# A change to a kernel

A Trainium2 kernel in raw Bass. Each change is traced through the code before it is run; then its result is given, and at the end why.

## The inputs

From the reference program:

~~~python
D_MODEL = 1024
BATCH = 1
SEQ = 256
DEPTH = 2
EPS = 1e-6
ROPE_THETA = 10000.0
MIX_WIDTH = 1024
RET_HEADS = 4
RET_HEAD_DIM = 128
RET_WIDTH = RET_HEADS * RET_HEAD_DIM
RET_CHUNK = 128
HGRN_HEADS = 4
HGRN_DK = 128
HGRN_DV = 128
HGRN_WIDTH = HGRN_HEADS * HGRN_DK
HGRN_CHUNK = 64
AB_IN = 4 * RET_WIDTH + 4 * HGRN_WIDTH
SB_HEADS = 4
SB_HEAD_DIM = 128
SB_WIDTH = SB_HEADS * SB_HEAD_DIM
DIFF_HEADS = 4
DIFF_QK_DIM = 64
DIFF_V_DIM = 128
DIFF_WIDTH = DIFF_HEADS * DIFF_V_DIM
CD_IN = 3 * SB_WIDTH + 3 * DIFF_WIDTH
Q_BLOCK = 128
N_GROUPS = 4
EXPERTS_PER_GROUP = 8
N_EXPERTS = N_GROUPS * EXPERTS_PER_GROUP
TOP_K = 2
EXPERT_FF = 512
ROW_BLOCK = 256
kernel_name = "hybrid_ret_hgrn2_stickbreak_diffattn_hiermoe"
F32 = jnp.float32
~~~

The reference program's inputs, by name, type and shape:

~~~text
x: float32 [1, 256, 1024]
positions: int32 [1, 256]
norm_mix: float32 [2, 1024]
norm_ffn: float32 [2, 1024]
w_in_ab: float32 [1, 1024, 4096]
w_out_ab: float32 [1, 1024, 1024]
ret_gnorm: float32 [1, 4, 128]
hgrn_lb_logits: float32 [3, 512]
hgrn_onorm: float32 [1, 4, 128]
w_in_cd: float32 [1, 1024, 3072]
w_out_cd: float32 [1, 1024, 1024]
diff_qnorm: float32 [1, 64]
diff_knorm: float32 [1, 64]
diff_lam_q1: float32 [1, 64]
diff_lam_k1: float32 [1, 64]
diff_lam_q2: float32 [1, 64]
diff_lam_k2: float32 [1, 64]
diff_subln: float32 [1, 128]
router_group_w: float32 [2, 1024, 4]
router_group_b: float32 [2, 4]
router_expert_w: float32 [2, 1024, 32]
router_expert_b: float32 [2, 32]
w_gate: float32 [2, 32, 1024, 512]
w_up: float32 [2, 32, 1024, 512]
w_down: float32 [2, 32, 512, 1024]
~~~

## The kernel

This version passes the check below. Parts that the changes do not touch are left out, as marked.

~~~python
from contextlib import ExitStack
import math
import numpy as np
import concourse.bass as bass
from concourse import mybir
ALU = mybir.AluOpType
ACT = mybir.ActivationFunctionType
F32 = mybir.dt.float32
I32 = mybir.dt.int32
AX = mybir.AxisListType.X
P = 128
SEQ = 256
D = 1024
LOG_EXP = "natural_log_exp_and_others"
TC = SEQ // P
KC = D // P
# ... lines 17 to 20 left out
SUB = 16
NSUB = SEQ // SUB
N_GROUPS = 4
PER_GROUP = 8
N_EXPERTS = N_GROUPS * PER_GROUP
FF = 512
FC = FF // P
SLOTS = 64
# ... lines 29 to 35 stand in the diff
UNITS_OUT = 2
UNITS_PAIR = 6
BIG = 1e30
LAM_INIT = 0.8 - 0.6 * math.exp(-0.3 * 1)
TWO_PI_HI = 6.28125
TWO_PI_LO = 2 * math.pi - 6.28125
# ... lines 42 to 46 left out
TRI = 384
# ... lines 48 to 50 left out
def shape_constants():
    p = np.arange(P)[:, None]
    f128, f256 = np.arange(P)[None, :], np.arange(SEQ)[None, :]
    parts = {}
    inv = [1.0 / (np.float32(10000.0) ** (np.arange(0, d, 2, dtype=np.float32) / np.float32(d))) for d in (128, 64)]
    parts["ident"] = (p == f128)
    parts["inv_freq"] = np.broadcast_to(np.concatenate(inv)[None, :], (P, 96))
    parts["before"] = (p < f128)
    parts["from_on"] = (p >= f128)
    parts["ones"] = np.ones((P, SEQ))
    parts["iota"] = np.broadcast_to(np.arange(SLOTS)[None, :], (P, SLOTS))
    parts["falling"] = np.broadcast_to((N_EXPERTS - np.arange(N_EXPERTS))[None, :], (P, N_EXPERTS))
# ... lines 63 to 77 left out
class InTurn:
    def __init__(self, eng, sem, base=0):
        self.eng, self.sem, self.base, self.n = eng, sem, base, 0
    def __call__(self, instruction):
        self.n += 1
        instruction.then_inc(self.sem, 1)
        self.eng.wait_ge(self.sem, self.base + self.n)
def build(nc, t, where, const_width, stop_after=4):
    with ExitStack() as ctx:
        def sb(name, shape, dt=F32):
            return ctx.enter_context(nc.sbuf_tensor(name, shape, dt))
        def sem(name):
            return ctx.enter_context(nc.semaphore(name))
        ring = sb("ring", [P, RING, UNIT])
        consts = sb("consts", [P, const_width])
        x = sb("x", [P, TC, D])
        h = sb("h", [P, TC, KC, P])
        hT = sb("hT", [P, KC, SEQ])
        mixed = sb("mixed", [P, TC, D])
        gain = sb("gain", [P, D])
        small = sb("small", [P, 96])
        pos_i = sb("pos_i", [P, TC], I32)
        rope = sb("rope", [P, 2, TC, 96])
        psum = ctx.enter_context(nc.psum_tensor("psum", [P, 8, 512], F32))
        def const(name):
            return consts[:, where[name][0]:where[name][1]]
        ident, before, from_on = const("ident"), const("before"), const("from_on")
# ... lines 105 to 107 left out
        arena = sb("arena", [P, arena_w])
# ... lines 109 to 138 left out
        xT = part("moe", KC * P, "p (c s) -> p c s", c=KC)
# ... lines 140 to 143 left out
        act_h = part("moe", FF, "p (c s) -> p c s", c=FC)
        actT = part("moe", FC * P, "p (c s) -> p c s", c=FC)
        y_sb = part("moe", D)
        rt = part("moe", 2048)
        rank = part("moe", TC * (N_EXPERTS + 2), "p (c e) -> p c e", c=TC)
        wtab = part("moe", TC * (N_EXPERTS + 2), "p (c e) -> p c e", c=TC)
# ... lines 150 to 155 stand in the diff
        dg = sb("dg", [P, 2, 64])
        dlam = sb("dlam", [P, 4, 64])
        subln = sb("subln", [P, HD])
        over_i = sb("over_i", [P, 2], I32)
        names = ["small_landed", "x_landed", "first_landed", "pos_landed", "lb_landed", "gain_landed", "gain_used", "unit_used", "stored",
                 "act_turn", "dve_turn", "rope_args", "rope_ready", "zeroed", "pos_ready",
                 "squares", "normed", "h_turned", "hT_ready", "lb_in", "lb_exp",
                 "f_sig", "keys_log", "f_ready", "f_log", "cum_ready", "q_sig", "mid_in", "mid_exp", "qe_ready",
                 "ke_ready", "scores_done", "st_ready", "pv_done", "sq_out", "out_used",
                 "roped", "turned", "turned_sb", "val_ready", "gate_sig", "gated", "mix_turned", "mixT_ready",
                 "out_first", "added", "finished", "finished_first",
# ... lines 167 to 173 stand in the diff
        over_landed = {(l, i): sem(f"over{l}_landed{i}") for l in range(2) for i in range(RING)}
        MOE_NAMES = ["sel_ready", "gathered", "xT_ready", "sig_ready", "act_ready",
                     "turned", "actT_ready", "y_ready", "spread_done", "round_done", "added",
                     "turn", "used"]
        M = {l: {n: sem(f"moe{l}_{n}") for n in MOE_NAMES} for l in range(2)}
        block = ctx.enter_context(nc.Block())
# ... lines 180 to 183 left out
        def wait_unit(eng, u):
            eng.wait_ge(landed[u % RING], 16 * (u // RING + 1))
        def and_wait(eng, instruction, signal, value):
            instruction.then_inc(signal, 1)
            eng.wait_ge(signal, value)
        def proj(g):
            return psum[:, 2 * (g % 2):2 * (g % 2) + 2, :]
        def wait_projected(eng, n):
            eng.wait_ge(S["unit_used"], n if n <= UNITS_IN[0] else unit_base(1) + n - UNITS_IN[0])
# ... lines 193 to 197 left out
        def _(sp):
            w_in = (t["w_in_ab"], t["w_in_cd"])
            w_out = (t["w_out_ab"], t["w_out_cd"])
            def load_unit(u, dst_cols, src):
                if u >= RING:
                    sp.wait_ge(S["unit_used"], u - RING + 1)
                sp.dma_start(dst_cols(ring[:, u % RING, :]), src).then_inc(landed[u % RING], 16)
            def pair_units(layer, pair):
                for w, rows in (("w_gate", KC), ("w_up", KC), ("w_down", FC)):
                    for e in range(2):
                        yield t[w][layer, bass.ds(2 * pair + e, 1)].rearrange("a (p c) n -> p (a c n)", c=rows)
            sp.dma_start(x[:, :, :], t["x"].rearrange("b (c p) d -> p (b c) d", p=P)).then_inc(S["x_landed"], 16)
            sp.dma_start(consts[:, 0:FIRST_CONSTS], t["consts"][:, 0:FIRST_CONSTS]).then_inc(S["first_landed"], 16)
            sp.dma_start(gain[:, :], t["norm_mix"][0:1, :].broadcast_to([P, D])).then_inc(S["gain_landed"], 16)
            def load_in(layer, n):
                b = BLOCKS[layer][n]
                src = w_in[layer][0].rearrange("(p c) n -> p c n", c=KC)[:, :, b * 512:(b + 1) * 512]
                load_unit(unit_base(layer) + n, lambda s: s.rearrange("p (c n) -> p c n", c=KC), src)
            load_in(0, 0)
            with nc.allow_non_contiguous_dma("small tables"):
# ... lines 218 to 220 left out
                small_loads = [
                    (consts[:, FIRST_CONSTS:], t["consts"][:, FIRST_CONSTS:]),
                    (retg[:, 0, :], t["ret_gnorm"].rearrange("a h d -> a (h d)").broadcast_to([P, GROUP_W])),
                    (retg[:, 1, :], t["hgrn_onorm"].rearrange("a h d -> a (h d)").broadcast_to([P, GROUP_W])),
                    (dg[:, 0, :], t["diff_qnorm"].broadcast_to([P, 64])),
                    (dg[:, 1, :], t["diff_knorm"].broadcast_to([P, 64])),
                    (dlam[:, 0, :], t["diff_lam_q1"].broadcast_to([P, 64])),
                    (dlam[:, 1, :], t["diff_lam_k1"].broadcast_to([P, 64])),
                    (dlam[:, 2, :], t["diff_lam_q2"].broadcast_to([P, 64])),
                    (dlam[:, 3, :], t["diff_lam_k2"].broadcast_to([P, 64])),
# ... lines 231 to 238 stand in the diff
                    sp.dma_start(dst, src).then_inc(S["small_landed"], 16)
            assert len(small_loads) == N_SMALL
            for layer in range(2):
                base = unit_base(layer)
                for n in range(2 if layer == 0 else 0, UNITS_IN[layer]):
                    load_in(layer, n)
                sp.wait_ge(S["gain_used"], 2 * layer + 1)
                sp.dma_start(gain[:, :], t["norm_ffn"][layer:layer + 1, :].broadcast_to([P, D])).then_inc(S["gain_landed"], 16)
                for n in range(UNITS_OUT):
                    src = w_out[layer][0, 512 * n:512 * (n + 1), :].rearrange("(c p) n -> p c n", p=P)
                    load_unit(base + UNITS_IN[layer] + n, lambda s: s.rearrange("p (c n) -> p c n", c=4), src)
                mb = moe_base(layer)
                with sp.Fori(0, PAIRS) as i:
                    for j, src in enumerate(pair_units(layer, i)):
                        sp.wait_ge(S["unit_used"], i * UNITS_PAIR + (mb + 2 * (j // 2) + 2 - RING))
                        sp.dma_start(ring[:, (mb + j) % RING, :], src).then_inc(landed[(mb + j) % RING], 16)
                sp.wait_ge(S["route_ready"], layer + 1)
                count = sp.value_load(over_i[0:1, layer:layer + 1], min_val=0, max_val=SEQ)
                with sp.If(count > SLOTS):
                    sp.wait_ge(S["unit_used"], mb + UNITS_PAIR * PAIRS)
                    m = M[layer]
                    for j, src in enumerate(pair_units(layer, 0)):
                        sp.dma_start(ring[:, j, :], src).then_inc(over_landed[layer, j], 16)
                    def over_pair(n, pair):
                        for j, src in enumerate(pair_units(layer, pair)):
                            sp.wait_ge(m["used"], (n - 1) * UNITS_PAIR + (2 * (j // 2) + 2))
                            sp.dma_start(ring[:, j, :], src).then_inc(over_landed[layer, j], 16)
# ... lines 266 to 273 left out
                if layer == 0:
                    sp.wait_ge(S["gain_used"], 2)
                    sp.dma_start(gain[:, :], t["norm_mix"][1:2, :].broadcast_to([P, D])).then_inc(S["gain_landed"], 16)
# ... lines 277 to 279 left out
        ACC, GATE, UP, YB = 0, 4, 5, 6
        def wait_pair(eng, layer, rnd, i, units):
            if isinstance(rnd, int):
                eng.wait_ge(S["unit_used"], i * UNITS_PAIR + (moe_base(layer) + units))
            else:
                eng.wait_ge(M[layer]["used"], (rnd - 1) * (PAIRS * UNITS_PAIR) + i * UNITS_PAIR + units)
        def moe_pe(pe, layer, over, rnd):
# ... lines 287 to 289 left out
            def gather():
                for c in range(KC):
                    for tc in range(TC):
                        mm = pe.matmul(psum[:, YB + c // 4, (c % 4) * P:(c % 4 + 1) * P], h[:, tc, c, :],
                                       sel[:, tc, :], start=tc == 0, stop=tc == TC - 1)
                mm.then_inc(m["gathered"], 1)
            def spread_back():
                for tc in range(TC):
                    for n in range(2):
                        mm = pe.matmul(psum[:, ACC + 2 * tc + n, :], spread[:, tc, :],
                                       y_sb[:, 512 * n:512 * (n + 1)], start=False, stop=False,
                                       skip_group_check=True)
                mm.then_inc(m["spread_done"], 1)
# ... lines 303 to 306 left out
                u = mb + j
                pe.wait_ge(landed[u % RING], i * 16 + 16 * (u // RING + 1))
                return ring[:, u % RING, :]
            used = m["used"] if over else S["unit_used"]
            pe.wait_ge(m["y_ready"], 2 * (n17 + 1))
            for b in range(4):
# ... lines 313 to 318 stand in the diff
                for bank, w in ((GATE, 0), (UP, 2)):
                    wa = unit(i, w).rearrange("p (c n) -> p c n", c=KC)
                    wb = unit(i, w + 1).rearrange("p (c n) -> p c n", c=KC)
                    for c in range(KC):
                        pe.matmul(psum[0:SLOTS, bank, :], xT[:, c, 0:SLOTS], wa[:, c, :],
                                       start=c == 0, stop=c == KC - 1)
                        mm = pe.matmul(psum[SLOTS:P, bank, :], xT[:, c, SLOTS:P], wb[:, c, :],
                                       start=c == 0, stop=c == KC - 1)
                    mm.then_inc(used, 2)
# ... lines 328 to 332 left out
                for c in range(FC):
                    pe.transpose(psum[:, GATE, c * P:(c + 1) * P], act_h[:, c, :], ident)
                for tc in range(TC):
                    mm = pe.transpose(psum[:, UP, tc * P:(tc + 1) * P], selw[:, tc, :], ident)
                mm.then_inc(m["turned"], 1)
# ... lines 338 to 341 left out
                for n in range(2):
                    for c in range(FC):
                        pe.matmul(psum[0:SLOTS, YB + n, :], actT[:, c, 0:SLOTS],
                                       wa[:, c, 512 * n:512 * (n + 1)], start=c == 0, stop=c == FC - 1)
                        mm = pe.matmul(psum[SLOTS:P, YB + n, :], actT[:, c, SLOTS:P],
                                       wb[:, c, 512 * n:512 * (n + 1)], start=c == 0, stop=c == FC - 1)
                mm.then_inc(used, 2)
# ... lines 349 to 370 left out
        def moe_dve(dve, layer, over, rnd, after_one_hots=None):
            m = M[layer]
            n17, n16 = rnd * (PAIRS + 1), rnd * PAIRS
            STEPS = 1
            def one_hots(pair):
                for e in range(2):
                    for tc in range(TC):
                        r = nc.vector.tensor_scalar(sel[:, tc, e * SLOTS:(e + 1) * SLOTS], const("iota"),
                                                    rank[:, tc, bass.ds(pair * 2 + e, 1)], None, ALU.is_equal)
                r.then_inc(m["sel_ready"], 1)
            def weighted(pair):
                for e in range(2):
                    for tc in range(TC):
                        r = nc.vector.tensor_scalar(selw[:, tc, e * SLOTS:(e + 1) * SLOTS], const("iota"),
                                                    rank[:, tc, bass.ds(pair * 2 + e, 1)],
                                                    wtab[:, tc, bass.ds(pair * 2 + e, 1)], ALU.is_equal, ALU.mult)
                return r
# ... lines 388 to 408 left out
            for tc in range(TC):
                r = nc.vector.tensor_tensor(x[:, tc, :], x[:, tc, :], flat(psum[:, 2 * tc:2 * tc + 2, :]), ALU.add)
            and_wait(dve, r, m["added"], rnd + 1)
        roots_asked, roots_taken = [], []
        def inverse_root(dve, instruction, turn, col, count):
            assert ROOTS[len(roots_asked)] == (col, count)
            roots_asked.append((col, count))
            instruction.then_inc(S["root_in"], 1)
            dve.wait_ge(S["root_out"], len(roots_asked))
            v, y, z = small[:, col:col + count], small[:, 64:64 + count], small[:, 80:80 + count]
            turn(nc.vector.tensor_tensor(z, y, y, ALU.mult))
            turn(nc.vector.tensor_tensor(z, z, v, ALU.mult))
            turn(nc.vector.tensor_scalar(z, z, -0.5, 1.5, ALU.mult, ALU.add))
            turn(nc.vector.tensor_tensor(v, y, z, ALU.mult))
        def take_root(act, turn):
            col, count = ROOTS[len(roots_taken)]
            roots_taken.append(col)
            act.wait_ge(S["root_in"], len(roots_taken))
# ... lines 427 to 455 stand in the diff
                for c in range(4):
                    mm = pe.transpose(psum[:, c // 2, (c % 2) * SEQ + tc * P:(c % 2) * SEQ + (tc + 1) * P],
                                      mixed[:, tc, (4 * half + c) * P:(4 * half + c + 1) * P], ident)
            mm.then_inc(S["mix_turned"], 1)
        def keep_mixT(half, copy):
# ... lines 461 to 465 left out
        def _(pe):
            def project(layer, n):
# ... lines 468 to 472 left out
                w = ring[:, u % RING, :].rearrange("p (c n) -> p c n", c=KC)
                banks = proj(g)
                if BLOCKS[layer][n] in TURNED[layer]:
                    for m in range(HEADS):
                        for c in range(KC):
                            mm = pe.matmul(banks[:, m // 2, (m % 2) * SEQ:(m % 2 + 1) * SEQ],
                                           w[:, c, m * P:(m + 1) * P], hT[:, c, :], start=c == 0, stop=c == KC - 1)
                else:
                    for tc in range(TC):
                        for c in range(KC):
                            mm = pe.matmul(banks[:, tc, :], hT[:, c, tc * P:(tc + 1) * P], w[:, c, :],
                                           start=c == 0, stop=c == KC - 1)
                mm.then_inc(S["unit_used"], 1)
            def causal(bank, q, k):
                pe.matmul(psum[:, bank, 0:SEQ], k[:, 0:P], q, start=True, stop=True)
                return pe.matmul(psum[:, bank, SEQ:TRI], k[:, P:SEQ], q[:, P:SEQ], start=True, stop=True)
            def attend(bank, hd, s, v):
                cols = slice(hd * HD, (hd + 1) * HD)
                pe.matmul(psum[:, bank, cols], s[:, 0:P], v[:, 0, cols], start=True, stop=True)
                pe.matmul(psum[:, bank + 1, cols], s[:, P:SEQ], v[:, 0, cols], start=True, stop=False)
                mm = pe.matmul(psum[:, bank + 1, cols], s[:, SEQ:TRI], v[:, 1, cols], start=False, stop=True)
                mm.then_inc(S["pv_done"], 1)
            def turn_roped(col):
                for hd in range(HEADS):
                    for tc in range(TC):
                        mm = pe.transpose(psum[:, 6 + hd // 2, (hd % 2) * SEQ + tc * P:(hd % 2) * SEQ + (tc + 1) * P],
                                          mixed[:, tc, col + hd * HD:col + (hd + 1) * HD], ident)
                mm.then_inc(S["turned"], 1)
            def project_out(layer):
                for half in range(2):
# ... lines 503 to 510 left out
                    for tc in range(TC):
                        for c in range(4):
                            for n in range(2):
                                mm = pe.matmul(psum[:, 4 + 2 * tc + n, :], hT[:, 4 * half + c, tc * P:(tc + 1) * P],
                                               w[:, c, 512 * n:512 * (n + 1)], start=half == 0 and c == 0,
                                               stop=half == 1 and c == 3)
                        if half == 1 and tc == 0:
                            mm.then_inc(S["out_first"], 1)
                    mm.then_inc(S["unit_used"], 1)
            def route_and_experts(layer):
# ... lines 521 to 527 stand in the diff
                                       rw[:, layer, c, :], start=c == 0, stop=c == KC - 1)
                mm.then_inc(S["logits_done"], 1)
                pe.wait_ge(S["picked_ready"], layer + 1)
                pe.matmul(psum[:, 5, 0:32], before, picked[:, 0, :], start=True, stop=True)
                pe.matmul(psum[:, 5, 32:64], before, picked[:, 1, :], start=True, stop=False)
                pe.matmul(psum[:, 5, 32:64], ones[:, 0:P], picked[:, 0, :], start=False, stop=True)
                pe.matmul(psum[:, 5, 64:96], ones[:, 0:P], picked[:, 0, :], start=True, stop=False)
                mm = pe.matmul(psum[:, 5, 64:96], ones[:, 0:P], picked[:, 1, :], start=False, stop=True)
                mm.then_inc(S["ranks_done"], 1)
                moe_pe(pe, layer, 0, 0)
                with pe.If(pe.value_load(over_i[0:1, layer:layer + 1], min_val=0, max_val=SEQ) > SLOTS):
# ... lines 539 to 552 left out
            def scores_hgrn(hd):
# ... lines 554 to 556 left out
                for i in range(NSUB):
                    q = q2T[:, hd, i * SUB:(i + 1) * SUB]
                    mm = pe.matmul(psum[:, bank, i * SUB:(i + 1) * SUB], ke0[:, i, :], q, start=True, stop=True)
                    if i >= NSUB // 2:
                        mm = pe.matmul(psum[:, bank, SEQ - P + i * SUB:SEQ - P + (i + 1) * SUB], ke1[:, i - NSUB // 2, :], q,
                                       start=True, stop=True)
                mm.then_inc(S["scores_done"], 1)
# ... lines 564 to 605 left out
            def stick_sums(hd):
# ... lines 607 to 609 left out
                pe.matmul(psum[:, 5, 0:SEQ], from_on, sbl[:, 0:SEQ], start=True, stop=False, skip_group_check=True)
                pe.matmul(psum[:, 5, P:SEQ], ones[:, 0:P], sbl[:, SEQ:TRI], start=False, stop=True, skip_group_check=True)
                mm = pe.matmul(psum[:, 5, SEQ:TRI], from_on, sbl[:, SEQ:TRI], start=True, stop=True, skip_group_check=True)
                mm.then_inc(S["stick_r"], 1)
            def diff_scores(hd):
                if hd >= 1:
                    pe.wait_ge(S["diff_in"], hd)
                for part_ in range(2):
                    rows = slice(64 * part_, 64 * part_ + 64)
                    pe.matmul(psum[:, 6 + part_, 0:P], q2T[rows, hd, 0:P], k2T[rows, hd, 0:P], start=True, stop=True)
                    mm = pe.matmul(psum[:, 6 + part_, P:TRI], q2T[rows, hd, P:SEQ], k2T[rows, hd, :], start=True, stop=True)
                mm.then_inc(S["scores_done"], 1)
            def diff_turn(hd):
# ... lines 623 to 626 left out
                pe.transpose(psum[:, hd % 2, 0:P], a[:, 0:P], ident)
                pe.transpose(psum[:, hd % 2, P:SEQ], a[:, P:SEQ], ident)
                pe.transpose(psum[:, hd % 2, SEQ:TRI], a[:, SEQ:TRI], ident).then_inc(S["diff_turned"], 1)
# ... lines 630 to 666 left out
        def _(act):
            turn = InTurn(act, S["act_turn"])
            def take_over_rounds(layer):
                with act.If(act.value_load(over_i[0:1, layer:layer + 1], min_val=0, max_val=SEQ) > SLOTS):
# ... lines 671 to 675 left out
                act.wait_ge(S["turned"], n)
                nc.scalar.copy(dst.rearrange("p (b a) t -> p b (a t)", b=2), psum[:, 6:8, :]).then_inc(S["turned_sb"], 1)
            def hT_half(n):
                act.wait_ge(S["h_turned"], n + 1)
                keep_hT(0, nc.scalar.copy).then_inc(S["hT_ready"], 1)
            def finish_mixer(layer):
# ... lines 682 to 689 stand in the diff
                act.wait_ge(S["top_diff"], layer + 1)
                nc.scalar.activation(rt[:, 8:10], rt[:, 8:10], ACT.Exp).then_inc(S["top_exp"], 1)
                nc.scalar.preload_act_table(ACT.Sigmoid)
            def keep_values(dst, g, ready):
                wait_projected(act, g + 1)
                nc.scalar.copy(flat(dst), flat(proj(g))).then_inc(S["val_ready"], 1)
                act.wait_ge(S["val_ready"], ready)
# ... lines 697 to 707 stand in the diff
            nc.scalar.activation(tmp, flat(proj(0)), ACT.Sigmoid)
            nc.scalar.activation(flat(cumf), flat(proj(0)), ACT.Sigmoid, scale=-1.0).then_inc(S["f_sig"], 1)
            act.wait_ge(S["f_sig"], 1)
            turn(nc.scalar.copy(small[0:1, 60:61], small[0:1, 0:1]))
            nc.scalar.copy(small[0:1, 61:62], small[0:1, 60:61]).then_inc(proj_used[0], 1)
            nc.scalar.preload_act_table_set(LOG_EXP)
# ... lines 714 to 721 left out
            def decayed_keys(hd):
# ... lines 723 to 727 left out
                for dst, s0, i0 in ((ke0, 0, 0), (ke1, P, NSUB // 2)):
                    for i in range(i0, NSUB):
                        n = min(P, SUB * (i + 1) - s0)
                        ins = nc.scalar.activation(dst[:, i - i0, 0:n], k2T[:, hd, s0:s0 + n], ACT.Exp, scale=-1.0,
                                                   bias=cumf[:, hd, SUB * i + SUB // 2 - 1:SUB * i + SUB // 2])
# ... lines 733 to 743 left out
            take_root(act, turn)
# ... lines 745 to 749 left out
            take_root(act, turn)
            wait_projected(act, 8)
            nc.scalar.activation(flat(qT), flat(proj(7)), ACT.Sigmoid).then_inc(S["gate_sig"], 1)
            finish_mixer(0)
            route(0)
            moe_act(act, 0, 0, 0)
# ... lines 756 to 762 stand in the diff
            for n in range(2):
                wait_projected(act, 9 + n)
                nc.scalar.copy((qT, kT)[n].rearrange("p h t -> p (h t)"), flat(proj(8 + n))).then_inc(S["turned_sb"], 1)
                act.wait_ge(S["turned_sb"], 3 + n)
                nc.scalar.copy(small[0:1, 61:62], small[0:1, 60:61]).then_inc(proj_used[n], 1)
            def stick_softplus(hd):
                act.wait_ge(S["stick_abs"], hd + 1)
                turn(nc.scalar.activation(sbe, sbe, ACT.Exp, scale=-1.0))
                nc.scalar.activation(sbe, sbe, ACT.Ln, bias=1.0).then_inc(S["stick_log"], 1)
# ... lines 772 to 774 left out
            def diff_squares(n):
# ... lines 776 to 778 left out
                nc.scalar.activation(tmp1, flat(proj(10 + n)), ACT.Square).then_inc(S["norm_sq"], 1)
            def diff_exp(hd):
# ... lines 781 to 783 left out
                for tc, cols in enumerate((slice(0, P), slice(P, TRI))):
                    for c in range(2):
                        j = at + 2 * tc + c
                        ins = nc.scalar.activation(s[:, c, cols], s[:, c, cols], ACT.Exp, bias=small[:, 8 + j:9 + j],
                                                   accum_out=small[:, 12 + j:13 + j])
# ... lines 789 to 796 left out
            take_root(act, turn)
# ... lines 798 to 800 left out
            take_root(act, turn)
# ... lines 802 to 818 left out
            take_root(act, turn)
            finish_mixer(1)
            route(1)
            moe_act(act, 1, 0, 0)
            take_over_rounds(1)
        @block.gpsimd
        def _(pool):
# ... lines 826 to 831 stand in the diff
            V = nc.vector
            def hT_half(n):
                dve.wait_ge(S["h_turned"], n + 1)
                keep_hT(1, V.tensor_copy).then_inc(S["hT_ready"], 1)
            def finish_mixer(layer):
                dve.wait_ge(S["mix_turned"], 2 * layer + 2)
                keep_mixT(1, V.tensor_copy).then_inc(S["mixT_ready"], 1)
                for tc in range(TC):
                    if tc == 0:
                        dve.wait_ge(S["out_first"], layer + 1)
                    else:
                        dve.wait_ge(S["unit_used"], moe_base(layer))
# ... lines 844 to 851 stand in the diff
                x1, x2 = src[:, :, :, 0:half], src[:, :, :, half:width]
                for_all = lambda tab: tab[:, :, cols].unsqueeze(2).broadcast_to([P, TC, n, half])
                c, s = for_all(cos_t), for_all(sin_t)
                turn(V.tensor_tensor(t1, x1, c, ALU.mult))
                turn(V.tensor_tensor(t2, x2, s, ALU.mult))
# ... lines 857 to 859 left out
                return V.tensor_tensor(dst[:, :, :, half:width], t1, t2, ALU.add)
            def inverse_rms(squares, col, count, width):
                r = small[:, col:col + count]
                turn(V.tensor_reduce(r, squares, AX, ALU.add))
                inverse_root(dve, V.tensor_scalar(r, r, 1.0 / width, EPS, ALU.mult, ALU.add), turn, col, count)
                return r
            def route(layer):
                def r3(at, n):
                    return rt[:, at:at + TC * n].rearrange("p (c n) -> p c n", c=TC)
                def over(a, n):
                    return a.unsqueeze(2).broadcast_to([P, TC, n])
                logits, gm, gs = r3(64, 36), rt[:, 10:12], rt[:, 12:14]
                g_hot, e_in, s32, hot1, hot2 = r3(160, 4), r3(192, 32), r3(256, 32), r3(320, 32), r3(384, 32)
                m1, m2, sc, pg = rt[:, 14:16], rt[:, 16:18], rt[:, 18:20], rt[:, 20:22]
                w1, w2 = rt[:, 22:24], rt[:, 24:26]
                gl = r3(0, 4)
                nc.vector.memset(wtab.rearrange("p c e -> p (c e)"), 0.0)
# ... lines 877 to 884 stand in the diff
                def one(a, tc):
                    return a[:, tc:tc + 1]
                def first_at(hot, values, top, n):
                    for tc in range(TC):
                        r = V.scalar_tensor_tensor(hot[:, tc], values[:, tc], one(top, tc), falling[:, tc, 0:n],
                                                   ALU.is_equal, ALU.mult)
                    turn(r)
                    turn(V.tensor_reduce(sc, hot, AX, ALU.max))
                first_at(g_hot, logits[:, :, 0:4], gm, 4)
                for tc in range(TC):
                    r = V.tensor_scalar(g_hot[:, tc], g_hot[:, tc], one(sc, tc), -1.0, ALU.is_equal, ALU.add)
                turn(r)
                by_group = e_in.rearrange("p c (g e) -> p c g e", g=N_GROUPS)
                for tc in range(TC):
                    r = V.scalar_tensor_tensor(by_group[:, tc], g_hot[:, tc, :].unsqueeze(2).broadcast_to([P, N_GROUPS, PER_GROUP]),
                                               BIG, logits[:, tc, 4:36].rearrange("p (g e) -> p g e", g=N_GROUPS),
                                               ALU.mult, ALU.add)
# ... lines 902 to 904 left out
                for tc in range(TC):
                    V.tensor_scalar(s32[:, tc], hot1[:, tc], one(sc, tc), -BIG, ALU.is_equal, ALU.mult)
                    r = V.tensor_scalar(hot2[:, tc], hot1[:, tc], one(sc, tc), None, ALU.is_equal)
                turn(r)
                V.tensor_copy(hot1, hot2)
                turn(V.tensor_tensor(s32, s32, e_in, ALU.add))
                turn(V.tensor_reduce(m2, s32, AX, ALU.max))
                first_at(hot2, s32, m2, 32)
                for tc in range(TC):
                    r = V.scalar_tensor_tensor(picked[:, tc], hot2[:, tc], one(sc, tc), hot1[:, tc], ALU.is_equal, ALU.add)
# ... lines 915 to 919 left out
                turn(V.scalar_tensor_tensor(s32, psum[:, 5, 0:64].rearrange("p (c n) -> p c n", c=TC), 1.0, picked,
                                            ALU.add, ALU.mult))
                V.tensor_scalar(rank[:, :, 0:32], s32, -1.0, None, ALU.add)
                turn(V.tensor_reduce(sc[:, 0:1], psum[:, 5, 64:96], AX, ALU.max))
                and_wait(dve, V.tensor_copy(over_i[:, layer:layer + 1], sc[:, 0:1]), S["route_ready"], layer + 1)
            def gates(layer):
# ... lines 926 to 930 left out
                turn(V.tensor_reduce(gs, gl, AX, ALU.add))
                turn(V.reciprocal(pg, gs))
                dve.wait_ge(S["top_exp"], layer + 1)
                turn(V.tensor_scalar(w1, rt[:, 8:10], 1.0, None, ALU.add))
# ... lines 935 to 940 left out
                for tc in range(TC):
                    r = V.scalar_tensor_tensor(wtab[:, tc, 0:32], hot2[:, tc], w2[:, tc:tc + 1], hot1[:, tc], ALU.mult, ALU.add)
                turn(r)
            def take_over_rounds(layer):
                with dve.If(dve.value_load(over_i[0:1, layer:layer + 1], min_val=0, max_val=SEQ) > SLOTS):
                    with dve.Fori(0, OVER_ROUNDS) as r:
                        m = M[layer]
                        V.tensor_scalar(rank[:, :, :], rank[:, :, :], -float(SLOTS), None, ALU.add).then_inc(m["round_done"], 1)
                        dve.wait_ge(m["round_done"], r + 1)
                        moe_dve(dve, layer, 1, r + 1)
# ... lines 951 to 957 stand in the diff
            turn(V.tensor_copy(small[:, 5:7], pos_i[:, :]))
            for tc in range(TC):
                turn(V.tensor_scalar(sin_t[:, tc, :], const("inv_freq"), small[:, 5 + tc:6 + tc], None, ALU.mult))
            turn(V.tensor_scalar(cos_t, sin_t, 1 / (2 * math.pi), ROUND, ALU.mult, ALU.add))
            turn(V.tensor_scalar(cos_t, cos_t, -ROUND, None, ALU.add))
            turn(V.scalar_tensor_tensor(sin_t, cos_t, -TWO_PI_HI, sin_t, ALU.mult, ALU.add))
            turn(V.scalar_tensor_tensor(sin_t, cos_t, -TWO_PI_LO, sin_t, ALU.mult, ALU.add))
            and_wait(dve, V.tensor_scalar(sin_t, sin_t, 3.14159, -3.14159, ALU.min, ALU.max), S["rope_args"], 1)
            dve.wait_ge(S["lb_landed"], 16)
            lb4 = small[:, 44:48]
            turn(V.tensor_tensor(lb4, lbt[:, 0, :], lbt[:, 1, :], ALU.max))
            turn(V.tensor_tensor(lb4, lb4, lbt[:, 2, :], ALU.max))
            and_wait(dve, V.tensor_tensor(lbt[:, :, :], lbt[:, :, :], lb4.unsqueeze(1).broadcast_to([P, 3, HEADS]), ALU.subtract),
                     S["lb_in"], 1)
            dve.wait_ge(S["lb_exp"], 1)
            turn(V.tensor_tensor(lb4, lbt[:, 0, :], lbt[:, 1, :], ALU.add))
            turn(V.tensor_tensor(lb4, lb4, lbt[:, 2, :], ALU.add))
            turn(V.reciprocal(lb4, lb4))
            turn(V.tensor_tensor(lbw[:, 0, :], lbt[:, 0, :], lb4, ALU.mult))
            turn(V.tensor_scalar(lbw[:, 1, :], lbw[:, 0, :], -1.0, 1.0, ALU.mult, ALU.add))
            dve.wait_ge(S["rope_ready"], 1)
            turn(V.tensor_tensor(cos_t, cos_t, cos_t, ALU.mult))
            turn(V.tensor_scalar(cos_t, cos_t, -2.0, 1.0, ALU.mult, ALU.add))
            dve.wait_ge(S["f_sig"], 1)
            for hd in range(HEADS):
                cols = slice(hd * SEQ, (hd + 1) * SEQ)
                V.tensor_scalar(tmp[:, cols], tmp[:, cols], lbw[:, 1, hd:hd + 1], lbw[:, 0, hd:hd + 1], ALU.mult, ALU.add)
                r = V.tensor_scalar(k2T[:, hd, :], cumf[:, hd, :], lbw[:, 1, hd:hd + 1], K_FLOOR, ALU.mult, ALU.max)
            turn(r)
# ... lines 987 to 992 stand in the diff
            dve.wait_ge(S["f_log"], 2)
            and_wait(dve, V.tensor_tensor(flat(k2T), flat(cumf), flat(k2T), ALU.subtract), S["keys_log"], 1)
            sub = flat(cumf).rearrange("p (i s) -> p i s", s=SUB)
            and_wait(dve, V.tensor_tensor(tmp.rearrange("p (i s) -> p i s", s=SUB), sub,
                                          sub[:, :, SUB // 2 - 1].unsqueeze(2).broadcast_to([P, HEADS * NSUB, SUB]), ALU.subtract),
# ... lines 998 to 1002 left out
            def rope_ret(g, col):
# ... lines 1004 to 1007 left out
                V.memset(small[:, 4:5], 0.0).then_inc(proj_used[g % 2], 1)
# ... lines 1009 to 1014 left out
            def gated_norm(which, bank, col):
# ... lines 1016 to 1019 left out
                and_wait(dve, V.tensor_tensor(heads(out), o, r.rearrange("p (c h) -> p c h", c=TC).unsqueeze(3)
                                              .broadcast_to([P, TC, HEADS, HD]), ALU.mult), S["out_used"], which + 1)
                g = retg[:, which, :].unsqueeze(1).broadcast_to([P, TC, GROUP_W])
# ... lines 1023 to 1041 left out
            gated_norm(1, 4, GROUP_W)
            silu_gate(7, flat(qT))
            gate_it(1, qT, GROUP_W)
            finish_mixer(0)
            route(0)
            moe_dve(dve, 0, 0, 0, gates)
# ... lines 1048 to 1054 stand in the diff
                r = V.tensor_reduce(small[:, 40 + i:41 + i], dlam[:, 2 * i, :], AX, ALU.add)
            and_wait(dve, r, S["lam_dot"], 1)
            dve.wait_ge(S["lam_exp"], 1)
            neg_lam = small[:, 42:43]
            turn(V.tensor_tensor(neg_lam, small[:, 41:42], small[:, 40:41], ALU.subtract))
            turn(V.tensor_scalar(neg_lam, neg_lam, -LAM_INIT, None, ALU.add))
# ... lines 1061 to 1064 left out
            def stick_l(hd):
                dve.wait_ge(S["stick_log"], hd + 1)
                turn(V.scalar_tensor_tensor(sbl, sbz[:, 0, :], 0.0, sbe, ALU.max, ALU.add))
                and_wait(dve, V.tensor_tensor(sbl, sbl, const("strict"), ALU.mult), S["stick_l"], hd + 1)
                turn(V.tensor_tensor(sbz[:, 1, :], sbz[:, 0, :], const("strict_add"), ALU.add))
# ... lines 1070 to 1073 left out
            def qk_norm_rope(n):
                g = 10 + n
                dve.wait_ge(S["norm_sq"], n + 1)
# ... lines 1077 to 1079 left out
                and_wait(dve, V.tensor_tensor(y, by(proj(g)), r.rearrange("p (c n) -> p c n", c=TC).unsqueeze(3)
                                              .broadcast_to([P, TC, 8, 64]), ALU.mult), proj_used[g % 2], 6)
                turn(V.tensor_tensor(tmp1.rearrange("p (n d) -> p n d", d=64), tmp1.rearrange("p (n d) -> p n d", d=64),
                                     dg[:, n, :].unsqueeze(1).broadcast_to([P, 16, 64]), ALU.mult))
# ... lines 1084 to 1086 left out
            def diff_in(hd):
                dve.wait_ge(S["scores_done"], (12, 13, 14, 15)[hd] + 1)
                s = dss[:, hd % 2]
                for c in range(2):
                    r = V.scalar_tensor_tensor(s[:, c, :], psum[:, 6 + c, 0:TRI], SCALE_DIFF, const("causal_add"),
                                               ALU.mult, ALU.add)
                and_wait(dve, r, S["diff_in"], hd + 1)
                at = 8 + 16 * (hd % 2)
                turn(V.tensor_reduce(small[:, at:at + 2], s[:, :, 0:P], AX, ALU.max))
                turn(V.tensor_reduce(small[:, at + 2:at + 4], s[:, :, P:TRI], AX, ALU.max))
                V.tensor_scalar(small[:, at:at + 4], small[:, at:at + 4], -1.0, None, ALU.mult).then_inc(S["diff_max"], 1)
            def diff_out(hd):
# ... lines 1099 to 1103 left out
                turn(V.reciprocal(small[:, at:at + 4], small[:, at:at + 4]))
                for tc in range(TC):
                    k = small[:, at + 2 * tc + 1:at + 2 * tc + 2]
                    turn(V.tensor_tensor(k, k, neg_lam, ALU.mult))
                for tc, cols in enumerate((slice(0, P), slice(P, TRI))):
                    turn(V.tensor_scalar(a[:, cols], s[:, 0, cols], small[:, at + 2 * tc:at + 2 * tc + 1], None, ALU.mult))
                    r = V.scalar_tensor_tensor(a[:, cols], s[:, 1, cols], small[:, at + 2 * tc + 1:at + 2 * tc + 2],
                                               a[:, cols], ALU.mult, ALU.add)
# ... lines 1112 to 1133 left out
            turn(V.tensor_tensor(heads(out), heads(psum[:, 2:4, :]), r.rearrange("p (c h) -> p c h", c=TC).unsqueeze(3)
                                 .broadcast_to([P, TC, HEADS, HD]), ALU.mult))
            for tc in range(TC):
                r = V.tensor_tensor(mixed[:, tc, GROUP_W:D].rearrange("p (h d) -> p h d", d=HD),
                                    mixed[:, tc, GROUP_W:D].rearrange("p (h d) -> p h d", d=HD),
                                    subln[:, :].unsqueeze(1).broadcast_to([P, HEADS, HD]), ALU.mult)
# ... lines 1140 to 1144 left out
            turn(V.memset(small[:, 4:5], 0.0))
            V.memset(small[:, 4:5], 0.0).then_inc(S["finished"], 1)
PARAMS = ["x", "positions", "norm_mix", "norm_ffn", "w_in_ab", "w_out_ab", "ret_gnorm", "hgrn_lb_logits",
          "hgrn_onorm", "w_in_cd", "w_out_cd", "diff_qnorm", "diff_knorm", "diff_lam_q1", "diff_lam_k1",
          "diff_lam_q2", "diff_lam_k2", "diff_subln", "router_group_w", "router_group_b",
          "router_expert_w", "router_expert_b", "w_gate", "w_up", "w_down"]
def kernel(**inputs):
# ... lines 1152 to 1159 left out
    t["out"] = nc.dram_tensor("out", (1, SEQ, D), F32, kind="ExternalOutput").ap()
# ... lines 1161 to 1163 left out
~~~

## The check

Each version is built for the chip and then run in the instruction-level simulator with its race detector on. The run must end, and the outputs must be finite and agree with the reference within bounds. A version can fail by a data race, a semaphore race, a deadlock, NaN or inf, wrong values, a read of memory that it has not written, or a refusal by the build. The simulator fills memory that was never written with NaN and refuses most reads of bytes that still belong to an earlier tile. The race detector takes semaphore waits and drains, with what follows from them, as order. Queue order serves between TensorE's matmuls and transposes, except in the row-tile case below; on another engine it does not order a compute instruction's write after an earlier compute instruction's read, whatever the distance. It also counts as data races, when nothing orders them, two engines on one PSUM bank and 32-partition quadrant, reads included; two matmuls from different row tiles of one tiling mode into one bank and quadrant; and two Pool instructions in which different Q7 cores both read or both write the same 16 partitions, the cores being counted from each operand's start partition. A wait on an engine's compute instruction covers its earlier compute instructions. Most reads of SBUF or PSUM bytes last written under another tensor's name are refused, padding included.

## Change 1, to the kernel above

~~~diff
--- before.py
+++ after.py
@@ -29,7 +29,7 @@
 PAIRS = N_EXPERTS // 2
 OVER_ROUNDS = SEQ // SLOTS - 1
 FIRST_CONSTS = P + 96
-N_SMALL = 18
+N_SMALL = 20
 RING = 6
 UNIT = 4096
 UNITS_IN = (8, 6)
@@ -150,6 +150,7 @@
         picked = part("moe", TC * N_EXPERTS, "p (c e) -> p c e", c=TC)
         rw = sb("rw", [P, 2, KC, 36])
         rb = sb("rb", [P, 2, 36])
+        gcol = sb("gcol", [P, 2, KC])
         lbt = sb("lbt", [P, 3, HEADS])
         lbw = sb("lbw", [P, 4, HEADS])
         retg = sb("retg", [P, 2, GROUP_W])
@@ -167,7 +168,7 @@
                  "stick_abs", "stick_log", "stick_l", "stick_r", "stick_arg", "stick_a",
                  "diff_in", "diff_max", "diff_exp", "diff_a", "diff_turned", "diff_aT", "lam_dot", "lam_exp",
                  "logits_done", "group_max", "group_exp", "top_diff", "top_exp", "picked_ready", "ranks_done",
-                 "route_ready", "norm_sq", "root_in", "root_out"]
+                 "route_ready", "norm_sq", "root_in", "root_out", "rms_ready", "router_ready"]
         S = {n: sem(n) for n in names}
         proj_used = [sem(f"proj_used{i}") for i in range(2)]
         landed = [sem(f"landed{i}") for i in range(RING)]
@@ -231,8 +232,9 @@
                     (subln[:, :], t["diff_subln"].broadcast_to([P, HD])),
                 ]
                 for l in range(2):
-                    small_loads.append((rw[:, l, :, 0:4], t["router_group_w"][l].rearrange("(p c) n -> p c n", c=KC)))
-                    small_loads.append((rw[:, l, :, 4:36], t["router_expert_w"][l].rearrange("(p c) n -> p c n", c=KC)))
+                    small_loads.append((gcol[:, l, :], t["norm_ffn"][l].rearrange("(c p) -> p c", p=P)))
+                    small_loads.append((rw[:, l, :, 0:4], t["router_group_w"][l].rearrange("(c p) n -> p c n", p=P)))
+                    small_loads.append((rw[:, l, :, 4:36], t["router_expert_w"][l].rearrange("(c p) n -> p c n", p=P)))
                     small_loads.append((rb[:, l, 0:4], t["router_group_b"][l:l + 1, :].broadcast_to([P, 4])))
                     small_loads.append((rb[:, l, 4:36], t["router_expert_b"][l:l + 1, :].broadcast_to([P, 32])))
                 for dst, src in small_loads:
@@ -313,6 +315,7 @@
                 pe.matmul(psum[:, ACC + b, :], spread[:, 0, :], y_sb[:, 0:512], start=True, stop=False,
                           skip_group_check=True)
             pe.wait_ge(m["sel_ready"], n17 + 1)
+            pe.wait_ge(S["normed"], TC * (2 * layer + 2))
             gather()
             with pe.Fori(0, PAIRS) as i:
                 pe.wait_ge(m["xT_ready"], n17 + i + 1)
@@ -427,29 +430,30 @@
             y = small[:, 64:64 + count]
             turn(nc.scalar.activation(y, small[:, col:col + count], ACT.Ln))
             nc.scalar.activation(y, y, ACT.Exp, scale=-0.5).then_inc(S["root_out"], 1)
-        def norm_act(act, turn, n):
+        def norm_act(act, n):
             for tc in range(TC):
                 if n % 2 == 1:
                     act.wait_ge(S["added"], (n - 1) + tc + 1)
                 nc.scalar.activation(mixed[:, tc, :], x[:, tc, :], ACT.Square,
                                      accum_out=small[:, tc:tc + 1]).then_inc(S["squares"], 1)
-            take_root(act, turn)
-        def norm_dve(dve, turn, n):
+        def norm_root(dve, turn, n):
             dve.wait_ge(S["squares"], TC * (n + 1))
             inverse_root(dve, nc.vector.tensor_scalar(small[:, 2:4], small[:, 0:2], 1.0 / D, EPS, ALU.mult, ALU.add), turn, 2, 2)
-            dve.wait_ge(S["gain_landed"], 16 * (n + 1))
+        def norm_apply(eng, ops, n):
+            eng.wait_ge(S["gain_landed"], 16 * (n + 1))
             for tc in range(TC):
-                nc.vector.scalar_tensor_tensor(
+                ops.scalar_tensor_tensor(
                     h[:, tc].rearrange("p c q -> p q c"), x[:, tc, :].rearrange("p (q c) -> p q c", c=KC),
-                    small[:, 2 + tc:3 + tc], gain[:, :].rearrange("p (q c) -> p q c", c=KC), ALU.mult, ALU.mult).then_inc(S["normed"], 1)
-            dve.wait_ge(S["normed"], TC * (n + 1))
-            nc.vector.memset(small[:, 4:5], 0.0).then_inc(S["gain_used"], 1)
+                    small[:, 2 + tc:3 + tc], gain[:, :].rearrange("p (q c) -> p q c", c=KC),
+                    ALU.mult, ALU.mult).then_inc(S["normed"], 1)
+            eng.wait_ge(S["normed"], TC * (n + 1))
+            ops.memset(small[:, 4:5], 0.0).then_inc(S["gain_used"], 1)
         def turn_h(pe, n):
             for tc in range(TC):
-                pe.wait_ge(S["normed"], TC * n + tc + 1)
+                pe.wait_ge(S["added"] if n % 2 else S["normed"], TC * (n // 2 if n % 2 else n) + tc + 1)
                 for c in range(KC):
-                    mm = pe.transpose(psum[:, c // 2, (c % 2) * SEQ + tc * P:(c % 2) * SEQ + (tc + 1) * P],
-                                      h[:, tc, c, :], ident)
+                    src = x[:, tc, c * P:(c + 1) * P] if n % 2 else h[:, tc, c, :]
+                    mm = pe.transpose(psum[:, c // 2, (c % 2) * SEQ + tc * P:(c % 2) * SEQ + (tc + 1) * P], src, ident)
             mm.then_inc(S["h_turned"], 1)
         def turn_mixed(pe, half):
             for tc in range(TC):
@@ -521,7 +525,7 @@
                 n = 2 * layer + 1
                 turn_h(pe, n)
                 pe.wait_ge(S["hT_ready"], 2 * (n + 1))
-                pe.wait_ge(S["small_landed"], 16 * N_SMALL)
+                pe.wait_ge(S["router_ready"], 2)
                 for tc in range(TC):
                     for c in range(KC):
                         mm = pe.matmul(psum[:, 4, tc * 36:(tc + 1) * 36], hT[:, c, tc * P:(tc + 1) * P],
@@ -682,8 +686,9 @@
                 act.wait_ge(S["mix_turned"], 2 * layer + 1)
                 keep_mixT(0, nc.scalar.copy).then_inc(S["mixT_ready"], 1)
                 nc.scalar.preload_act_table_set(LOG_EXP)
-                norm_act(act, turn, 2 * layer + 1)
+                norm_act(act, 2 * layer + 1)
                 hT_half(2 * layer + 1)
+                take_root(act, turn)
             def route(layer):
                 act.wait_ge(S["group_max"], layer + 1)
                 nc.scalar.activation(rt[:, 0:8], rt[:, 0:8], ACT.Exp).then_inc(S["group_exp"], 1)
@@ -697,11 +702,12 @@
                 nc.scalar.copy(small[0:1, 61:62], small[0:1, 60:61]).then_inc(proj_used[g % 2], 1)
             nc.scalar.preload_act_table_set(LOG_EXP)
             act.wait_ge(S["x_landed"], 16)
-            norm_act(act, turn, 0)
+            norm_act(act, 0)
+            take_root(act, turn)
+            hT_half(0)
             act.wait_ge(S["rope_args"], 1)
             turn(nc.scalar.activation(cos_t, sin_t, ACT.Sin, scale=0.5))
             nc.scalar.activation(sin_t, sin_t, ACT.Sin).then_inc(S["rope_ready"], 1)
-            hT_half(0)
             act.wait_ge(S["lb_in"], 1)
             nc.scalar.activation(lbt[:, :, :], lbt[:, :, :], ACT.Exp).then_inc(S["lb_exp"], 1)
             wait_projected(act, 1)
@@ -756,7 +762,8 @@
             take_over_rounds(0)
             nc.scalar.preload_act_table_set(LOG_EXP)
             act.wait_ge(S["finished_first"], 1)
-            norm_act(act, turn, 2)
+            norm_act(act, 2)
+            take_root(act, turn)
             hT_half(2)
             act.wait_ge(S["lam_dot"], 1)
             nc.scalar.activation(small[:, 40:42], small[:, 40:42], ACT.Exp).then_inc(S["lam_exp"], 1)
@@ -826,6 +833,9 @@
             pool.wait_ge(S["h_turned"], 1)
             nc.gpsimd.memset(ke0, 0.0)
             nc.gpsimd.memset(ke1, 0.0).then_inc(S["zeroed"], 1)
+            for layer in range(2):
+                pool.wait_ge(S["rms_ready"], layer + 1)
+                norm_apply(pool, nc.gpsimd, 2 * layer + 1)
         @block.vector
         def _(dve):
             turn = InTurn(dve, S["dve_turn"])
@@ -844,8 +854,9 @@
                     V.tensor_tensor(x[:, tc, :], x[:, tc, :], flat(psum[:, 4 + 2 * tc:6 + 2 * tc, :]),
                                     ALU.add).then_inc(S["added"], 1)
                 dve.wait_ge(S["added"], 2 * layer + 2)
-                norm_dve(dve, turn, 2 * layer + 1)
                 hT_half(2 * layer + 1)
+                norm_root(dve, turn, 2 * layer + 1)
+                V.memset(small[:, 7:8], 0.0).then_inc(S["rms_ready"], 1)
             def rope_by_head(src, dst, width, cols, t1, t2):
                 half = width // 2
                 n = GROUP_W // width
@@ -877,8 +888,10 @@
                 nc.vector.memset(rank.rearrange("p c e -> p (c e)"), -1.0)
                 clear_outputs(layer)
                 dve.wait_ge(S["logits_done"], layer + 1)
-                bias = rb[:, layer, :].unsqueeze(1).broadcast_to([P, TC, 36])
-                turn(V.tensor_tensor(logits, psum[:, 4, 0:72].rearrange("p (c n) -> p c n", c=TC), bias, ALU.add))
+                for tc in range(TC):
+                    r = V.scalar_tensor_tensor(logits[:, tc], psum[:, 4, 36 * tc:36 * (tc + 1)], small[:, 2 + tc:3 + tc],
+                                               rb[:, layer, :], ALU.mult, ALU.add)
+                turn(r)
                 turn(V.tensor_reduce(gm, logits[:, :, 0:4], AX, ALU.max))
                 and_wait(dve, V.tensor_tensor(gl, logits[:, :, 0:4], over(gm, 4), ALU.subtract), S["group_max"], layer + 1)
                 falling = const("falling").unsqueeze(1).broadcast_to([P, TC, 32])
@@ -951,7 +964,8 @@
                 with dve.Else():
                     dve.nop()
             dve.wait_ge(S["x_landed"], 16)
-            norm_dve(dve, turn, 0)
+            norm_root(dve, turn, 0)
+            norm_apply(dve, V, 0)
             dve.wait_ge(S["first_landed"], 16)
             dve.wait_ge(S["pos_landed"], 16)
             hT_half(0)
@@ -987,6 +1001,9 @@
             and_wait(dve, V.tensor_scalar(tmp, tmp, F_FLOOR, None, ALU.max), S["f_ready"], 1)
             dve.wait_ge(S["f_log"], 1)
             dve.wait_ge(S["small_landed"], 16 * N_SMALL)
+            for l in range(2):
+                V.tensor_tensor(rw[:, l], rw[:, l], gcol[:, l, :].unsqueeze(2).broadcast_to([P, KC, 36]),
+                                ALU.mult).then_inc(S["router_ready"], 1)
             for hd in range(HEADS):
                 r = V.tensor_tensor_scan(cumf[:, hd, :], ones, tmp[:, hd * SEQ:(hd + 1) * SEQ], 0.0, ALU.mult, ALU.add)
             and_wait(dve, r, S["cum_ready"], 1)
@@ -1048,7 +1065,8 @@
             take_over_rounds(0)
             turn(V.memset(small[:, 4:5], 0.0))
             V.memset(small[:, 4:5], 0.0).then_inc(S["finished_first"], 1)
-            norm_dve(dve, turn, 2)
+            norm_root(dve, turn, 2)
+            norm_apply(dve, V, 2)
             hT_half(2)
             for i in range(2):
                 turn(V.tensor_tensor(dlam[:, 2 * i, :], dlam[:, 2 * i, :], dlam[:, 2 * i + 1, :], ALU.mult))
~~~

### Trace

1. Hunks in order.
   - `N_SMALL` goes from 18 to 20.
   - New `gcol` [P, 2, KC].
   - New semaphores `rms_ready` and `router_ready`.
   - Small loads: two `gcol` loads, and `rw` is read as `(c p)` instead of `(p c)`.
   - `moe_pe`: a wait on `normed` before `gather()`.
   - `norm_act` loses `take_root`; `norm_dve` splits into `norm_root` and `norm_apply(eng, ops, n)`; `turn_h` reads `x` for odd n, after `added`.
   - Router matmul: waits on `router_ready` instead of `small_landed`.
   - ACT: `take_root` placed after `hT_half` for odd n; `hT_half(0)` moved before the rope sines.
   - Pool: two `norm_apply` calls, writing `h`, `small[:, 4:5]`, `normed` and `gain_used`.
   - DVE: `finish_mixer` does `hT_half`, `norm_root`, then a memset of `small[:, 7:8]`. Logits take the scale `small[:, 2+tc]`, and `rw` is multiplied by `gcol`. Calls for n = 0 and 2 are split.

2. Counts and space. Two extra loads, one per layer, take 18 to 20, and DVE waits 16*20 = 320. `gcol` adds 2*8*4 = 64 bytes per partition, which is small. Its bytes are landed by DMA under its own name before the `router_ready` multiplies. This closes.

3. Router values. For odd n, `turn_h` takes `x[:, tc, c*P:(c+1)*P]`, so `hT[p, c]` holds column c*128+p. `rw` and `gcol` use `(c p) -> p c`, the same column. The logits become psum * rms + bias, with the norm gain folded into `rw`. That equals the former product. The experts use `h`, which Pool still writes as `p q c` with column q*8+c, matching the `(p c)` rows of the expert weights. Values close.

4. Does PE read `x` too early? For n=1 the target is 2*0+tc+1, so 1 and 2; for n=3 it is 2*1+tc+1, so 3 and 4. DVE increments `added` once per tc per layer, for 1, 2, 3, 4. Banks 0 to 3 are written by the transposes while DVE may still add from bank 6 or 7, which are other banks. The next `x` writes come in the MoE epilogue, behind PE's later signals. Closed.

5. Roots and deadlock. For odd n, ACT runs squares, `hT_half`, `take_root`; DVE runs adds, `hT_half`, `norm_root`. PE needs only `added` for `h_turned`, so neither waits in a circle. For n=0, ACT does squares, root, `hT_half(0)`, then waits `rope_args`. DVE does root, apply, `hT_half(0)`, then produces `rope_args`. The order agrees. The order of roots relative to each other is unchanged.

6. `normed` values: DVE gives 1, 2; Pool 3, 4; DVE 5, 6; Pool 7, 8. `gather()` waits 4 for layer 0 and 8 for layer 1, and an over round repeats a value already met. DVE's 5 and 6 need `gain_landed` 48, whose DMA follows `gain_used` 2, which follows Pool's own wait for 4. So no other increment can meet that wait. `gain_used` is DVE, Pool, DVE, Pool in the same chain, and SP waits 1, 2, 3. No semaphore race.

7. Pool's operands. `x`, `small`, `gain` and `h` are all SBUF, so the Trainium skill's ban on GpSimd touching PSUM is kept. All start at partition 0, so each Q7 core stays on its own 16 partitions. `rms_ready` is raised by a DVE instruction after `norm_root` completed through `turn`, so `small[:, 2:4]` and the `x` sums are visible. `gain_landed` 16*(n+1) = 32 covers the gain. Whether the builder takes `scalar_tensor_tensor` on Pool is not stated by the Trainium skill; nothing printed shows a refusal.

8. Later writers of what Pool reads. DVE rewrites `x` in the MoE epilogue after PE work that followed `normed` >= 4, so both Pool products are covered. `small[:, 2:4]` is rewritten in `norm_root(dve, turn, 2)`, also after the MoE. `gain` is reloaded after `gain_used` 2. These close.

9. The scratch column. `norm_apply` ends with `ops.memset(small[:, 4:5], 0.0).then_inc(S["gain_used"], 1)`. Formerly this was always DVE; for n=1 and n=3 it is now Pool. Who else writes column 4? DVE does: `V.memset(small[:, 4:5], 0.0).then_inc(proj_used[g % 2], 1)` in `rope_ret`, then `turn(V.memset(small[:, 4:5], 0.0))` and the `finished_first` memset after `take_over_rounds(0)`, and the same pair before `finished`.

10. The earlier DVE writes precede `rms_ready` 1, which Pool waits on, so they are ordered before Pool's memset. Are the later ones ordered after it? The memset's only signal is `gain_used` 2. Its reader is SP's `sp.wait_ge(S["gain_used"], 2)`, which leads to the third gain DMA and `gain_landed` 48. DVE waits for 48 in `norm_apply(dve, V, 2)`, which comes after the two memsets at `finished_first`.

11. Is there another path? DVE's MoE work depends on PE, which waited `normed` >= 4. That count comes from the two Pool products, and the memset is issued after Pool's own wait for them. A wait covers an instruction and earlier ones, not the later memset. In the printed lines SP's expert loads wait on `unit_used` or `m["used"]`, not `gain_used`, and SP's wait for 2 sits after the expert loop and the over branch. Lines 266 to 273 are left out, but no printed DVE wait before `finished_first` depends on SP having passed `gain_used` 2.

12. So Pool's memset of `small[:, 4:5]` for n=1 and DVE's first memset after layer 0 write the same bytes on all partitions with no order between them. That the MoE takes far longer in time is not order for the detector, and equal values do not supply one. Layer 1 repeats it: Pool's n=3 memset gives `gain_used` 4, for which no printed wait exists, and DVE's two memsets before `finished` write column 4.

13. Remaining places. `small[:, 7:8]` is written by DVE only in the printed lines, beside `small[:, 5:7]` and `small[:, 8:...]`. The `rw` multiply is in place, one instruction per layer on disjoint halves, and PE waits for 2. The new logits instruction has one PSUM input, inside the one-PSUM-input limit the Trainium skill gives for VectorE.

14. Weighing. Values, counts and progress hold. The fault is the write-write pair on `small[:, 4:5]` between Pool and DVE, met first at the end of layer 0 on every schedule the detector sees. A refusal of the Pool instruction is the lesser possibility. The forecast is a data race.

Verdict before the run: it fails with a data race (chance of passing: 14 in 100).

### Result

The version was refused by the build.

~~~text
ValueError: I-2391: Engine Pool is invalid for TensorScalarPtr instruction. Must be DVE. A scalar_tensor_tensor runs only on the Vector engine (DVE), and the compiler refuses the program. Use nc.vector.scalar_tensor_tensor
  line 1179, in kernel: build(nc, t, where, consts.shape[1])
  line 831, in build: @block.gpsimd
  line 838, in _: norm_apply(pool, nc.gpsimd, 2 * layer + 1)
  line 445, in norm_apply: ops.scalar_tensor_tensor(
~~~

## Trying a fix

The build refuses a TensorScalarPtr instruction on Pool: `pool` passes `nc.gpsimd` at line 838, and line 445 issues `ops.scalar_tensor_tensor`, which only DVE runs. The new `norm_apply(pool, nc.gpsimd, 2 * layer + 1)` set it off. The repair keeps both odd-n products on Pool in another form: a `tensor_tensor` with the gain, then one with the broadcast rms, the second waiting for the first because it reads `h` back. The refusal also hid the race of steps 9 to 12: Pool's memset of `small[:, 4:5]` is unordered with DVE's memsets after each MoE. Letting the second gain product raise `gain_used` supplies both the inner wait and the release of `gain`, with no memset. Patching the Pool block leaves the DVE calls of `norm_apply` unchanged.

~~~diff
--- before.py
+++ after.py
@@ -836,5 +836,14 @@
             for layer in range(2):
                 pool.wait_ge(S["rms_ready"], layer + 1)
-                norm_apply(pool, nc.gpsimd, 2 * layer + 1)
+                pool.wait_ge(S["gain_landed"], 16 * (2 * layer + 2))
+                for tc in range(TC):
+                    r = nc.gpsimd.tensor_tensor(
+                        h[:, tc].rearrange("p c q -> p q c"), x[:, tc, :].rearrange("p (q c) -> p q c", c=KC),
+                        gain[:, :].rearrange("p (q c) -> p q c", c=KC), ALU.mult)
+                and_wait(pool, r, S["gain_used"], 2 * layer + 2)
+                for tc in range(TC):
+                    scaled = h[:, tc].rearrange("p c q -> p (c q)")
+                    nc.gpsimd.tensor_tensor(scaled, scaled, small[:, 2 + tc:3 + tc].broadcast_to([P, D]),
+                                            ALU.mult).then_inc(S["normed"], 1)
         @block.vector
         def _(dve):
~~~

Pool now issues only `tensor_tensor` on SBUF operands starting at partition 0. Waiting for `gain_used` 2 or 4 orders the in-place products after both gain products, and `normed` still reaches 4 and 8 before `gather()`. The column 4 race disappears with the memset. No semaphore or storage is added. New risks are the broadcast form on Pool, slightly different rounding, and a second fault hidden by the refusal, perhaps in the left-out lines. A pass is the likelier outcome. Chance of passing: 82 in 100.

The patched version passed the check.

The run confirms that the build takes `tensor_tensor` on Pool with the broadcast factor, and that order and values hold in the simulator; the patched version was not run on a chip. The patch cures the fault for the check. It gives up the single fused product for n = 1 and 3. Only the added lines are `tensor_tensor` alone: the Pool block still issues its `memset` instructions on `ke0` and `ke1`. That the refusal hid a race on `small[:, 4:5]` was never run, and dropping the `memset` was not tested alone.

## Why change 1 failed

The deciding rule comes from the message: a `scalar_tensor_tensor` runs only on the Vector engine. Before the change `norm_dve` named `nc.vector` itself, which protected the operation; the parameter `ops` removed that protection. The Trainium skill's page "GPSIMD Engine Reference" describes a `TENSOR_TENSOR` on that engine, and this is the form the repair uses.

On a chip. The build refuses this version, so no program exists and nothing reaches a chip.

The trace in hindsight. Step 7 went wrong. It closed with "nothing printed shows a refusal", treating silence as permission. It tested memory and partitions, but it only raised the question of the operation itself and left it open. The call and the helper's instruction were both printed; the instruction takes a per-partition pointer scalar and two tensors, while the Pool compute instructions printed before the change are `memset` only. Step 14 then ranked a refusal below the race, although a refusal comes before any simulation.

The second fault, of steps 9 to 12, was not run. By the printed lines no order connects Pool's `memset` with DVE's pair before `finished_first`, but "on every schedule" rests on partly unseen code. The patched version does not have it: Pool no longer writes `small`, and its second gain product raises `gain_used`.

To carry over. When a helper that took `nc.vector` is given an engine parameter and called with `nc.gpsimd`, check every instruction in it for being legal on Pool before studying order: `scalar_tensor_tensor` is refused there, while the `tensor_tensor` multiplies of the repair build.
